# A change to a kernel

A Trainium2 kernel in raw Bass. Each change is traced through the code before it is run; then its result is given, and at the end why.

## The inputs

From the reference program:

~~~python
D_MODEL = 1024
BATCH = 1
SEQ = 2048
DEPTH = 1
DEC_BATCH = 8
DEC_SEQ = 1
PAST_LEN = 16384
PAGE_SIZE = 128
D_POOL = D_MODEL // 2
N_POOL_GROUPS = 4
POOL_GROUP_DIM = D_POOL // N_POOL_GROUPS
POOL_WINDOWS = (2, 4, 8, 16)
POOL_BUF = max(POOL_WINDOWS) - 1
D_SGU = D_MODEL // 2
SGU_HEADS = 4
SGU_HEAD_DIM = D_SGU // SGU_HEADS
CHUNK = 128
D_MIX = D_POOL + D_SGU
D_IN = D_POOL + 2 * D_SGU
N_GROUPS = 4
EXPERTS_PER_GROUP = 8
N_EXPERTS = N_GROUPS * EXPERTS_PER_GROUP
TOP_K_INNER = 2
D_EXPERT = 512
DISPATCH_BLOCK = 128
DEEPNORM_ALPHA = (2.0 * DEPTH) ** 0.25
DEEPNORM_BETA = (8.0 * DEPTH) ** -0.25
LN_EPS = 1e-5
kernel_name = "hymba_pool_sgu_hmoe_deepnorm_adaln_step"
_drawn_inputs = setup_inputs
def setup_inputs(seed: int = 0) -> dict:
    key = jax.random.key(seed)
    ks = jax.random.split(key, 32)
    nrm = lambda k, s, sc: jax.random.normal(k, s, jnp.float32) * sc
    Dm = D_MODEL
    return {
        "x_prompt": nrm(ks[0], (BATCH, SEQ, Dm), 1.0),
        "x_sample": nrm(ks[1], (DEC_BATCH, DEC_SEQ, Dm), 1.0),
        "state_pool": nrm(ks[2], (DEPTH, DEC_BATCH, POOL_BUF, D_POOL), 1.0),
        "c_prompt": nrm(ks[3], (BATCH, Dm), 1.0),
        "c_sample": nrm(ks[4], (DEC_BATCH, Dm), 1.0),
        "w_ada": nrm(ks[5], (DEPTH, Dm, 6 * Dm), 0.1 * Dm ** -0.5),
        "b_ada": nrm(ks[6], (DEPTH, 6 * Dm), 0.01),
        "w_in": nrm(ks[7], (DEPTH, Dm, D_IN), Dm ** -0.5),
        "pool_w": nrm(ks[8], (DEPTH, N_POOL_GROUPS, POOL_GROUP_DIM, POOL_GROUP_DIM), POOL_GROUP_DIM ** -0.5),
        "pool_scale": 1.0 + nrm(ks[9], (DEPTH, D_POOL), 0.1),
        "sgu_norm_g": 1.0 + nrm(ks[10], (DEPTH, D_SGU), 0.1),
        "sgu_w": nrm(ks[11], (DEPTH, SGU_HEADS, CHUNK, CHUNK), CHUNK ** -0.5),
        "sgu_b": 1.0 + nrm(ks[12], (DEPTH, SGU_HEADS, CHUNK), 0.1),
        "w_out": nrm(ks[13], (DEPTH, D_MIX, Dm), DEEPNORM_BETA * D_MIX ** -0.5),
        "ln1_g": 1.0 + nrm(ks[14], (DEPTH, Dm), 0.05),
        "ln1_b": nrm(ks[15], (DEPTH, Dm), 0.02),
        "router_g_w": nrm(ks[16], (DEPTH, Dm, N_GROUPS), Dm ** -0.5),
        "router_g_b": nrm(ks[17], (DEPTH, N_GROUPS), 0.01),
        "router_e_w": nrm(ks[18], (DEPTH, Dm, N_EXPERTS), Dm ** -0.5),
        "router_e_b": nrm(ks[19], (DEPTH, N_EXPERTS), 0.01),
        "exp_w_gate": nrm(ks[20], (DEPTH, N_EXPERTS, Dm, D_EXPERT), Dm ** -0.5),
        "exp_w_up": nrm(ks[21], (DEPTH, N_EXPERTS, Dm, D_EXPERT), Dm ** -0.5),
        "exp_w_down": nrm(ks[22], (DEPTH, N_EXPERTS, D_EXPERT, Dm), DEEPNORM_BETA * D_EXPERT ** -0.5),
        "ln2_g": 1.0 + nrm(ks[23], (DEPTH, Dm), 0.05),
        "ln2_b": nrm(ks[24], (DEPTH, Dm), 0.02),
    }
def setup_inputs(seed=0):
    import zlib
    import numpy as np
    out = dict(_drawn_inputs(seed))
    spreads = {}
    factors = {'b_ada': 3.41, 'router_g_b': 24.829, 'router_e_b': 6.404, 'ln2_b': 2.847}
    for name, (base, spread) in spreads.items():
        noise = np.random.default_rng([zlib.crc32(name.encode()), seed]).standard_normal(out[name].shape)
        drawn = base * np.exp(spread * noise) if base else spread * noise
        out[name] = __import__('jax').numpy.asarray(drawn.astype(out[name].dtype))
    for name, factor in factors.items():
        out[name] = (out[name] * factor).astype(out[name].dtype)
    return out
~~~

## The kernel

This version passes the check below. Parts that the changes do not touch are left out, as marked.

~~~python
import concourse.bass as bass
from concourse import mybir
from contextlib import ExitStack
ALU = mybir.AluOpType
ACT = mybir.ActivationFunctionType
AX_X = mybir.AxisListType.X
F32 = mybir.dt.float32
F32R = mybir.dt.float32r
BF16 = mybir.dt.bfloat16
I32 = mybir.dt.int32
U32 = mybir.dt.uint32
ds = bass.ds
P = 128
BANK = 512
WINDOWS = (2, 4, 8, 16)
# ... lines 16 to 18 left out
class Region:
    def __init__(self, nc, start, end):
        self.nc, self.at, self.end = nc, start, end
    def take(self, name, shape, dtype):
        n = mybir.dt.size(dtype)
        for s in shape[1:]:
            n *= s
        t = self.nc.alloc_sbuf_tensor_at(name, shape, dtype, offset=self.at)
        self.at += (n + 31) // 32 * 32
        assert self.at <= self.end, (name, self.at - self.end)
        return t
class Chain:
    def __init__(self, eng, sem):
        self.eng, self.sem, self.n = eng, sem, 0
    def add(self, ins):
        self.n += 1
        ins.then_inc(self.sem, 1)
    def wait(self):
        self.eng.wait_ge(self.sem, self.n)
    def link(self, ins):
        self.add(ins)
        self.wait()
# ... lines 41 to 45 left out
def hybrid_trunk(nc, x_prompt, x_sample, state_pool, c_prompt, c_sample, w_ada, b_ada, w_in, pool_w, pool_scale,
# ... lines 47 to 49 left out
    SEQ, D = x_prompt.shape[1:]
    NS = x_sample.shape[0]
    NT = SEQ // P
    KD = D // P
    DP = state_pool.shape[3]
    BUF = state_pool.shape[2]
    NG = pool_w.shape[1]
    NH = sgu_w.shape[1]
# ... lines 58 to 62 left out
    NC = NS + 1
# ... lines 64 to 71 left out
    w_out_v = w_out[0].rearrange("(k p) n -> p k n", p=P)
# ... lines 73 to 76 left out
    mod_d = nc.dram_tensor("mod_rows", [NC, 6 * D], F32).ap()
# ... lines 78 to 82 left out
    with ctx:
        sems = []
        def sem(name):
            sems.append(nc.alloc_semaphore(name=name))
            return sems[-1]
# ... lines 88 to 91 left out
        MIX0 = last.end
        W0 = MIX0 + 2 * KD * D * 4 + 64
        W1 = W0 + 3 * KD * FE * 4
        W2 = W1 + 3 * KD * FE * 4
        END = nc.sbuf_usable_end // 32 * 32 - KD * NS * 4
        ident = last.take("ident", [P, P], F32)
        ones = last.take("ones", [P, P], BF16)
        before = last.take("before", [P, P], BF16)
# ... lines 100 to 102 left out
        eps = last.take("eps", [P, 1], F32)
# ... lines 104 to 120 left out
        mixT_s = nc.alloc_sbuf_tensor_at("mixT_s", [P, KD, NS], F32, offset=END)
        ada0 = nc.alloc_sbuf_tensor_at("ada0", [P, KD, 4 * BANK], F32, offset=MIX0)
        r = Region(nc, MIX0, END)
        wi_hi = [r.take(f"wi_hi{k}", [P, 3 * BANK], F32R) for k in range(KD)]
# ... lines 125 to 130 stand in the diff
        w_in_raw = nc.alloc_sbuf_tensor_at("w_in_raw", [P, RING, 3 * BANK], F32, offset=r.at)
        ring_end = r.at + RING * 3 * BANK * 4
# ... lines 133 to 144 stand in the diff
        band0 = r.take("band0", [P, NG, P], F32)
        bandp = r.take("bandp", [P, NG, P], F32)
        vstat = r.take("vstat", [P, NH, 6], F32)
        vmv = r.take("vmv", [P, NH, 2], F32)
        vstd = r.take("vstd", [P, NH], F32)
        vinv = r.take("vinv", [P, NH], F32)
        bt = r.take("bt", [P, NH], F32)
        psc = r.take("psc", [P, NG], F32)
        b0s = r.take("b0s", [P, NH], F32)
        w0s = r.take("w0s", [P, NH], F32)
# ... lines 155 to 166 stand in the diff
        wo_lo = [r.take(f"wo_lo{k}", [P, D], F32R) for k in range(KD)]
        w_out_raw = nc.alloc_sbuf_tensor_at("w_out_raw", [P, KD, D], F32, offset=W0)
        OH0 = END - NTT * 2 * P * 2
        oh_lo = nc.alloc_sbuf_tensor_at("oh_lo", [P, NTT, 2, P], BF16, offset=OH0)
        small = Region(nc, W0 + EARLY * 2 * 2 * FE * 4, OH0)
# ... lines 172 to 195 left out
        std = small.take("std", [P, 1], F32)
        inv = small.take("inv", [P, 1], F32)
# ... lines 198 to 266 left out
        bank = [ps2[i // 2][:, (i % 2) * BANK:(i % 2 + 1) * BANK] for i in range(8)]
        def mod_row(j):
            return mod_d[NS:NS + 1, j * D:(j + 1) * D].partition_broadcast(P)
        def is0(s):
            return isinstance(s, int) and s == 0
# ... lines 272 to 274 left out
        s_ws = sem("sgu_w_loaded")
# ... lines 276 to 279 left out
        s_chp = sem("pool_chain")
        s_chv = sem("vector_chain")
        s_cha = sem("scalar_chain")
# ... lines 283 to 285 left out
        s_wsp = sem("wsT_in_psum")
        s_wsT = sem("wsT_ready")
# ... lines 288 to 293 stand in the diff
                sp.dma_start(c_raw[0:NS, :], c_sample).then_inc(s_c, 16)
# ... lines 295 to 300 stand in the diff
                for j in range(4):
                    sp.dma_start(mod_d[:, j * BANK:(j + 1) * BANK], acc[32 * j:32 * j + NC, 0, :]).then_inc(s_mods, 16)
# ... lines 303 to 306 left out
            def _(act):
                act.dma_start(wst_raw[:, :, :], sgu_w[0].rearrange("h t s -> t h s")).then_inc(s_ws, 16)
                for g in range(NA):
                    for j in range(4):
                        at = (4 * g + j) * BANK
                        act.dma_start(acc[32 * j:32 * j + NC, g, :],
                                      row(b_ada[0, at:at + BANK], NC)).then_inc(s_small, 16)
                act.dma_start(pw[:, :, :], pool_w[0].rearrange("g c d -> c g d")).then_inc(s_small, 16)
# ... lines 315 to 332 left out
                nc.scalar.copy(wsT[:, :, :], bank[1].rearrange("p (h s) -> p h s", s=P)).then_inc(s_wsT, 1)
            @block.gpsimd
            def _(pool):
# ... lines 336 to 343 left out
                ch.add(nc.gpsimd.memset(p_sb[1][:, :], 0.0))
                ch.add(nc.gpsimd.memset(picked[:, NT, :, :], 0.0))
                ch.add(nc.gpsimd.memset(rank[:, NT, :], 0.0))
                ch.add(nc.gpsimd.memset(tops[:, NT, :, :], 0.0))
# ... lines 348 to 354 stand in the diff
                                               base=0, pattern=[[-1, P]], channel_multiplier=1))
                ch.add(nc.gpsimd.affine_select(out=before[:, :], in_=before[:, :], compare_op=ALU.is_gt, fill=0.0,
                                               base=0, pattern=[[1, P]], channel_multiplier=-1))
                for g, w in enumerate(WINDOWS):
# ... lines 359 to 364 left out
                ch.wait()
                pool.sem_inc(s_const, 1)
                pool.wait_ge(s_wsT, 1)
                nc.gpsimd.affine_select(out=wsT[:, :, :], in_=wsT[:, :, :], compare_op=ALU.is_ge, fill=0.0,
                                        base=0, pattern=[[0, NH], [1, P]], channel_multiplier=-1).then_inc(s_const, 1)
# ... lines 370 to 372 left out
            def _(dve):
# ... lines 374 to 376 left out
                for g, w in enumerate(WINDOWS):
                    ch.link(nc.vector.tensor_scalar(invc[:, :], iota[:, :], 1.0, float(w), ALU.add, ALU.min))
                    ch.link(nc.vector.reciprocal(invc[:, :], invc[:, :]))
                    ch.link(nc.vector.tensor_tensor(band0[:, g, :], band[:, g, :], invc[:, :], ALU.mult))
# ... lines 381 to 386 stand in the diff
                    q = slice(32 * j, 32 * j + NC)
                    ch.add(nc.vector.tensor_tensor(acc[q, 0, :], bank[2][q, :], acc[q, 0, :], ALU.add))
                ch.restart()
                dve.sem_inc(s_modr, 1)
# ... lines 391 to 410 left out
        s_sc1r = sem("scale1_ready")
        s_x = [sem(f"x_loaded{i}") for i in range(2)]
        s_adal = [sem(f"ada_loaded{i}") for i in range(2)]
        s_ck = sem("c_tile_ready")
        s_h = sem("h_ready")
        s_hTp = sem("hT_in_psum")
        s_hTh = sem("hT_hi_ready")
        s_hT = sem("hT_ready")
        s_wih = sem("w_in_hi_ready")
        s_wil = sem("w_in_lo_ready")
        s_pp = sem("p_in_psum")
        s_up = sem("u_in_psum")
        s_vp = sem("v_in_psum")
        s_p = sem("p_saved")
        s_u = sem("u_saved")
        s_bd = sem("band_done")
        s_dT = sem("dT_saved")
        s_am = sem("pool_mm_done")
        s_a = sem("a_saved")
        s_var = sem("v_var_ready")
        s_std = sem("v_std_ready")
        s_vn = sem("vn_ready")
        s_z = sem("z_done")
        s_g = sem("g_ready")
        s_gTp = sem("gT_in_psum")
        s_gT = sem("gT_saved")
# ... lines 437 to 449 stand in the diff
        with nc.Block() as block:
            @block.gpsimd
# ... lines 452 to 457 stand in the diff
                    pool.dma_start(mix_d[ds(t * P, P), :], mix_o[:, :, :].rearrange("p k c -> p (k c)")).then_inc(s_mos, 16)
                    for n in range(PER):
# ... lines 460 to 464 left out
            @block.sync
            def _(sp):
# ... lines 467 to 510 stand in the diff
                        pe.wait_ge(s_hT, t)
                    for k in range(KD):
                        ins = nc.tensor.transpose(ps2[0][:, k * P:k * P + rows], h_t[0:rows, k * P:(k + 1) * P],
                                                  ident[0:rows, 0:rows])
                    ins.then_inc(s_hTp, 1)
                def project(t, b, part, out, signal, free, rows=P):
                    if free is not None:
# ... lines 518 to 532 stand in the diff
                        nc.tensor.matmul(bank[5][:, q], p_sb[b][:, q], mats[:, g, :], start=True, stop=False)
                        ins = nc.tensor.matmul(bank[5][:, q], p_sb[1 - b][:, q], bandp[:, g, :], start=False, stop=True)
# ... lines 535 to 541 stand in the diff
                                               start=True, stop=True)
                    ins.then_inc(s_am, 1)
                def gating(t):
                    pe.wait_ge(s_vn, t + 1)
# ... lines 546 to 550 left out
                def g_transposes(t):
                    pe.wait_ge(s_g, t + 1)
                    pe.wait_ge(s_dT, t + 1)
                    for h in range(NH):
                        ins = nc.tensor.transpose(bank[5][:, h * P:(h + 1) * P], g_sb[:, h * P:(h + 1) * P], ident[:, :])
                    ins.then_inc(s_gTp, 1)
                def ada_pair_unit(i, b):
                    pe.wait_ge(s_adal[b], i * 16 + 16)
                    for j in range(4):
                        ins = nc.tensor.matmul(bank[6][32 * j:32 * j + NC, :], cT_k[:, :],
                                               ada_st[b][:, j * BANK:(j + 1) * BANK], start=True, stop=True)
                    ins.then_inc(s_ad, 1)
                def tile(t, b, i):
# ... lines 564 to 585 stand in the diff
                    for b in range(2):
                        tile(i * 2 + b, b, i)
# ... lines 588 to 618 stand in the diff
                def modulate(t, b, rows=P):
                    dve.wait_ge(s_x[b], x_count(t, b))
                    if not (isinstance(t, int) and t == 0):
                        dve.wait_ge(s_hTp, t)
                    ch.link(nc.vector.tensor_tensor(h_t[0:rows, :], x_t[b][0:rows, :], sc1[0:rows, :], ALU.mult))
                    nc.vector.tensor_tensor(h_t[0:rows, :], h_t[0:rows, :], sh1[0:rows, :], ALU.add).then_inc(s_h, 1)
                def split_lo(k):
                    dve.wait_ge(s_wih, k + 1)
                    nc.vector.tensor_tensor(wi_lo[k][:, :], w_in_raw[:, k % RING, :], wi_hi[k][:, :].bitcast(F32),
                                            ALU.subtract).then_inc(s_wil, 1)
                def save_hT_lo(t, b, rows=P):
                    dve.wait_ge(s_hTh, t + 1)
                    nc.vector.tensor_tensor(hT_lo[b][:, :, 0:rows],
                                            ps2[0][:, :].rearrange("p (k t) -> p k t", k=KD)[:, :, 0:rows],
                                            hT_hi[b][:, :, 0:rows].bitcast(F32), ALU.subtract).then_inc(s_hT, 1)
                def x_count(t, b):
                    return (t - b) * 8 + 16
                def save_dT(t):
# ... lines 637 to 639 left out
                    nc.vector.tensor_copy(dT[:, :, :], bank[5].rearrange("p (g t) -> p g t", g=NG)).then_inc(s_dT, 1)
                def gate(t):
                    dve.wait_ge(s_z, t + 1)
                    dve.wait_ge(s_u, t + 1)
                    if not (isinstance(t, int) and t == 0):
                        dve.wait_ge(s_gTp, t)
# ... lines 646 to 649 left out
                    ch.wait()
                    dve.sem_inc(s_g, 1)
                def add_unit(t, b):
                    dve.wait_ge(s_ad, t + 1)
                    for j in range(4):
                        q = slice(32 * j, 32 * j + NC)
# ... lines 656 to 661 stand in the diff
                def head_norm(t, rows=P):
                    dve.wait_ge(s_vp, t + 1)
                    if not (isinstance(t, int) and t == 0):
                        dve.wait_ge(s_z, t)
                    v = bank[4]
                    for h in range(NH):
                        ch.add(nc.vector.bn_stats(vstat[0:rows, h, :], v[0:rows, h * P:(h + 1) * P]))
                    ch.wait()
                    for h in range(NH):
                        ch.add(nc.vector.bn_aggr(vmv[0:rows, h, :], vstat[0:rows, h, :]))
                    ch.wait()
                    dve.sem_inc(s_var, 1)
                    dve.wait_ge(s_std, t + 1)
                    ch.link(nc.vector.reciprocal(vinv[0:rows, :], vstd[0:rows, :]))
                    for h in range(NH):
                        q = slice(h * P, (h + 1) * P)
                        ch.add(nc.vector.tensor_scalar(vn[0:rows, q], v[0:rows, q], vmv[0:rows, h, 0:1],
                                                       vinv[0:rows, h:h + 1], ALU.subtract, ALU.mult))
                    ch.wait()
                    nc.vector.tensor_tensor(vn[0:rows, :], vn[0:rows, :], sg_bc[0:rows, :], ALU.mult).then_inc(s_vn, 1)
                def tile(t, b, i):
                    lead = isinstance(t, int) and t == 0
# ... lines 684 to 697 left out
                    split_lo(k)
                dve.wait_ge(s_sc1, 32)
# ... lines 700 to 708 stand in the diff
                    for b in range(2):
                        tile(i * 2 + b, b, i)
# ... lines 711 to 750 stand in the diff
                ch = Chain(act, s_cha)
                def save_p(t, b, rows=P):
                    act.wait_ge(s_pp, t + 1)
                    if not (isinstance(t, int) and t == 0):
                        act.wait_ge(s_bd, t)
                    nc.scalar.copy(p_sb[b][0:rows, :], bank[2][0:rows, :]).then_inc(s_p, 1)
                def save_u(t, rows=P):
                    act.wait_ge(s_up, t + 1)
                    if not (isinstance(t, int) and t == 0):
                        act.wait_ge(s_g, t)
# ... lines 761 to 774 stand in the diff
                    act.wait_ge(s_gTp, t + 1)
                    nc.scalar.copy(mix_o[:, NG:NG + NH, :], bank[5].rearrange("p (h c) -> p h c", h=NH)).then_inc(s_gT, 1)
                def save_hT(t, b, rows=P):
                    act.wait_ge(s_hTp, t + 1)
                    if not (isinstance(t, int) and t < 2):
                        act.wait_ge(s_vp, t - 1)
                    nc.scalar.copy(hT_hi[b][:, :, 0:rows],
                                   ps2[0][:, :].rearrange("p (k t) -> p k t", k=KD)[:, :, 0:rows]).then_inc(s_hTh, 1)
                def split_hi(k):
                    act.wait_ge(s_win[k % RING], k // RING * 16 + 16)
                    nc.scalar.copy(wi_hi[k][:, :], w_in_raw[:, k % RING, :]).then_inc(s_wih, 1)
                def std_v(t, rows=P):
                    act.wait_ge(s_var, t + 1)
                    nc.scalar.activation(vstd[0:rows, :], vmv[0:rows, :, 1], ACT.Sqrt, bias=eps[0:rows, :]).then_inc(s_std, 1)
                def tile(t, b):
# ... lines 790 to 808 stand in the diff
                    for b in range(2):
# ... lines 810 to 830 stand in the diff
        s_sc2 = sem("scale_rows_ready")
        s_nrow = sem("norm_rows_ready")
# ... lines 833 to 885 left out
        with nc.Block() as block:
            @block.sync
            def _(sp):
# ... lines 889 to 896 stand in the diff
                for t in range(2):
                    sp.dma_start(x_r[t][:, :], xp[t * P:(t + 1) * P, :]).then_inc(s_xr[t], 16)
                sp.wait_ge(s_wol, KD)
                for dst, j in ((g1_s, 2), (sc2_s, 4), (sh2_s, 3)):
                    sp.dma_start(dst[:, :], mod_d[0:NS, j * D:(j + 1) * D]).then_inc(s_bcs, 16)
# ... lines 902 to 926 left out
            def _(pe):
                def project(t, b, units):
                    rows = rows_of(t)
                    if units.start == 0:
                        pe.wait_ge(s_ml, t + 1)
                        if not (isinstance(t, int) and t < 2):
                            pe.wait_ge(s_mixr, t - 1)
                    for k in units:
                        if is0(t):
                            pe.wait_ge(s_wol, k + 1)
                        terms = ((mix_hi, wo_hi), (mix_hi, wo_lo), (mix_lo, wo_hi))
                        for m, (a, w) in enumerate(terms):
                            for n in range(2):
                                q = slice(n * BANK, (n + 1) * BANK)
                                ins = nc.tensor.matmul(ps2[b][0:rows, q], a[b][:, k, 0:rows], w[k][:, q],
                                                       start=(k == 0 and m == 0), stop=(k == KD - 1 and m == 2))
                    if units.stop == KD:
                        ins.then_inc(s_mix, 1)
# ... lines 945 to 1025 left out
            def _(dve):
# ... lines 1027 to 1040 left out
                def moments(t):
# ... lines 1042 to 1134 left out
            def _(act):
# ... lines 1136 to 1143 left out
                def normalise(t):
# ... lines 1145 to 1148 left out
                    nc.scalar.activation(t_r[0:n, :], t_r[0:n, :], ACT.Identity, bias=nb1[0:n, :],
                                         scale=inv[0:n, :]).then_inc(s_nrm, 1)
# ... lines 1151 to 1304 left out
        s_sg = sem("silu_ready")
# ... lines 1306 to 1490 left out
        with nc.Block() as block:
# ... lines 1492 to 1560 left out
            def _(dve):
# ... lines 1562 to 1580 left out
                def scale(t, b):
# ... lines 1582 to 1585 left out
                def moments(t, b):
# ... lines 1587 to 1603 left out
            def _(act):
                ch = Chain(act, s_cha)
                def weights(t, b):
# ... lines 1607 to 1609 left out
                    for m in range(2):
                        ch.add(nc.scalar.activation(dg[b % 2][m][0:n, 0:n], ident[0:n, 0:n], ACT.Copy,
                                                    scale=wt[0:n, ds(t, 1), m:m + 1].rearrange("p a n -> p (a n)")))
                    ch.wait()
                    act.sem_inc(s_dg, 1)
                def norm(t, b):
# ... lines 1616 to 1619 left out
                    nc.scalar.activation(f_b[b][0:n, :], f_b[b][0:n, :], ACT.Identity, bias=nb2[b % 2][0:n, :],
                                         scale=iv2[b % 2][0:n, :]).then_inc(s_nm, 1)
# ... lines 1622 to 1633 left out
def kernel(**inputs):
# ... lines 1635 to 1640 left out
    for name in _INS:
        a = _np.ascontiguousarray(inputs[name])
        arrays[f"in_{name}_dram"] = a
        args.append(nc.dram_tensor(f"in_{name}_dram", a.shape, _mybir.dt.from_np(a.dtype), kind="ExternalInput").ap())
    for i, shape in enumerate(_OUTS):
        args.append(nc.dram_tensor(f"out_{i}_dram", shape, _mybir.dt.float32, kind="ExternalOutput").ap())
# ... lines 1647 to 1649 left out
~~~

## The check

Each version is built for the chip and then run in the instruction-level simulator with its race detector on. The run must end, and the outputs must be finite and agree with the reference within bounds. A version can fail by a data race, a semaphore race, a deadlock, NaN or inf, wrong values, a read of memory that it has not written, or a refusal by the build. The simulator fills memory that was never written with NaN and refuses most reads of bytes that still belong to an earlier tile. The race detector takes semaphore waits and drains, with what follows from them, as order. Queue order serves between TensorE's matmuls and transposes, except in the row-tile case below; on another engine it does not order a compute instruction's write after an earlier compute instruction's read, whatever the distance. It also counts as data races, when nothing orders them, two engines on one PSUM bank and 32-partition quadrant, reads included; two matmuls from different row tiles of one tiling mode into one bank and quadrant; and two Pool instructions in which different Q7 cores both read or both write the same 16 partitions, the cores being counted from each operand's start partition. A wait on an engine's compute instruction covers its earlier compute instructions. Most reads of SBUF or PSUM bytes last written under another tensor's name are refused, padding included.

## Change 1, to the kernel above

~~~diff
--- before.py
+++ after.py
@@ -125,6 +125,7 @@
         wi_lo = [r.take(f"wi_lo{k}", [P, 3 * BANK], F32R) for k in range(KD)]
         x_t = [r.take(f"x_t{i}", [P, D], F32) for i in range(2)]
         h_t = r.take("h_t", [P, D], F32)
+        hT_place = r.at + D * 4
         hT_hi = [r.take(f"hT_hi{i}", [P, KD, P], F32R) for i in range(2)]
         hT_lo = [r.take(f"hT_lo{i}", [P, KD, P], F32R) for i in range(2)]
         RING = KD // 2
@@ -133,12 +134,14 @@
         ada_st = [r.take(f"ada_st{i}", [P, 4 * BANK], F32) for i in range(2)]
         mix_o = r.take("mix_o", [P, KD, P], F32)
         vn = r.take("vn", [P, DP], F32)
+        g_place = r.at
         g_sb = r.take("g_sb", [P, DP], F32)
         assert r.at == ring_end
         sc1 = r.take("sc1", [P, D], F32)
         sh1 = r.take("sh1", [P, D], F32)
         sg_bc = r.take("sg_bc", [P, DP], F32)
         p_sb = [r.take(f"p_sb{i}", [P, DP], F32) for i in range(2)]
+        u_place = r.at
         u_sb = r.take("u_sb", [P, DP], F32)
         dT = r.take("dT", [P, NG, P], F32)
         band = r.take("band", [P, NG, P], F32)
@@ -155,12 +158,28 @@
         wsT = r.take("wsT", [P, NH, P], F32)
         pw = r.take("pw", [P, NG, P], F32)
         invc = r.take("invc", [P, P], F32)
+        z_place = r.at
         zrow = r.take("zrow", [P, D], F32)
         wst_raw = nc.alloc_sbuf_tensor_at("wst_raw", [P, NH, P], F32, offset=MIX0 + KD * 4 * BANK * 4)
         c_raw = nc.alloc_sbuf_tensor_at("c_raw", [NC, D], F32, offset=MIX0 + KD * 4 * BANK * 4 + 4096)
-        r = Region(nc, MIX0, W0)
+        rs = Region(nc, MIX0 + KD * 4 * BANK * 4 + 2 * D * 4, MIX0 + 2 * KD * 3 * BANK * 4)
         hist_len = [w - 1 for w in WINDOWS]
-        hist = [r.take(f"hist{g}", [NS, hist_len[g], P], F32) for g in range(NG)]
+        hist = [rs.take(f"hist{g}", [NS, hist_len[g], P], F32) for g in range(NG)]
+        hsum = r.take("hsum", [NS, DP], F32)
+        p_s = r.take("p_s", [NS, DP], F32)
+        hT_s = [r.take(f"hT_s{i}", [P, KD, NS], F32R) for i in range(2)]
+        dT_s = r.take("dT_s", [P, NG, NS], F32)
+        stat_s = r.take("stat_s", [NS, NH * 10], F32)
+        def place_of(name, t, shape):
+            return nc.alloc_sbuf_tensor_at(name, shape, F32, offset=places[t])
+        places = {"hT_hi1": hT_place, "hT_lo1": hT_place + 2 * D * 4, "x_t1": MIX0 + 2 * KD * 3 * BANK * 4 + D * 4,
+                  "u_dT": u_place, "zrow": z_place, "g_sb": g_place}
+        x_s = place_of("x_s", "hT_hi1", [NS, D])
+        h_s = place_of("h_s", "hT_lo1", [NS, D])
+        sc1_s = place_of("sc1_s", "u_dT", [NS, D])
+        sh1_s = place_of("sh1_s", "x_t1", [NS, D])
+        uv_s = place_of("uv_s", "zrow", [NS, 2, DP])
+        g_s = place_of("g_s", "g_sb", [NS, DP])
         EARLY = 2
         r = Region(nc, MIX0, W0)
         wo_hi = [r.take(f"wo_hi{k}", [P, D], F32R) for k in range(KD)]
@@ -288,6 +307,7 @@
         s_adap = sem("ada_in_psum")
         s_modr = sem("mod_rows_ready")
         s_mods = sem("mod_rows_stored")
+        s_hist = sem("history_loaded")
         with nc.Block() as block:
             @block.sync
             def _(sp):
@@ -295,6 +315,10 @@
                 sp.dma_start(c_raw[NS:NC, :], c_prompt).then_inc(s_c, 16)
                 for k in range(KD):
                     sp.dma_start(ada0[:, k, :], w_ada_v[k, 0]).then_inc(s_ada0[k], 16)
+                    if k == KD // 2:
+                        for g in range(NG):
+                            sp.dma_start(hist[g][:, :, :],
+                                         state_pool[0, :, BUF - hist_len[g]:BUF, g * P:(g + 1) * P]).then_inc(s_hist, 16)
                 for k in range(2):
                     sp.dma_start(w_in_raw[:, k, :], w_in_v[:, k, :]).then_inc(s_win[k], 16)
                 sp.wait_ge(s_modr, 1)
@@ -348,7 +372,6 @@
                 ch.add(nc.gpsimd.memset(top[:, :, :], -BIG))
                 ch.add(nc.gpsimd.memset(seen[:, :], 0.0))
                 ch.add(nc.gpsimd.memset(seen_b[:, :], 0.0))
-                ch.add(nc.gpsimd.memset(zrow[:, :], 0.0))
                 ch.add(nc.gpsimd.memset(eps[:, :], LN_EPS))
                 ch.wait()
                 ch.add(nc.gpsimd.affine_select(out=ident[:, :], in_=ident[:, :], compare_op=ALU.not_equal, fill=1.0,
@@ -381,6 +404,10 @@
                     ch.add(nc.vector.tensor_tensor(band0[:, g, :], band0[:, g, :], ident[:, :], ALU.subtract))
                     ch.add(nc.vector.scalar_tensor_tensor(band[:, g, :], band[:, g, :], 1.0 / w, ident[:, :],
                                                           ALU.mult, ALU.subtract))
+                dve.wait_ge(s_hist, 16 * NG)
+                for g in range(NG):
+                    ch.add(nc.vector.tensor_reduce(hsum[:, g * P:(g + 1) * P],
+                                                   hist[g][:, :, :].rearrange("b w c -> b c w"), AX_X, ALU.add))
                 dve.wait_ge(s_small, 16 * (4 * NA + 10))
                 dve.wait_ge(s_adap, 1)
                 for j in range(4):
@@ -437,13 +464,30 @@
         s_ad = sem("ada_unit_done")
         s_aa = sem("ada_unit_added")
         s_ps = sem("pool_state_stored")
-        s_hist = sem("history_loaded")
-        s_hs = sem("history_used")
-        s_vs = sem("sgu_v_stored")
-        s_sc1s = sem("sample_scale1_loaded")
-        s_sc1sr = sem("sample_scale1_ready")
-        s_smu = sem("sample_g_ready")
+        s_sld = sem("sample_rows_loaded")
+        s_ssc = sem("sample_scale1_ready")
+        s_sh = sem("sample_h_ready")
+        s_shTp = sem("sample_hT_in_psum")
+        s_shTh = sem("sample_hT_hi_ready")
+        s_shT = sem("sample_hT_ready")
+        s_sin = sem("sample_projection_in_psum")
+        s_sp = sem("sample_p_saved")
+        s_su = sem("sample_u_saved")
+        s_svar = sem("sample_v_var_ready")
+        s_sstd = sem("sample_v_std_ready")
+        s_svn = sem("sample_vn_ready")
+        s_sd = sem("sample_d_ready")
+        s_sdp = sem("sample_dT_in_psum")
+        s_sdT = sem("sample_dT_ready")
+        s_sam = sem("sample_pool_mm_done")
+        s_sa = sem("sample_a_saved")
+        s_sg = sem("sample_g_ready")
+        s_sgp = sem("sample_gT_in_psum")
+        s_sgT = sem("sample_gT_saved")
+        s_vs = sem("sample_states_stored")
+        s_wo = [sem(f"w_out_loaded{k}") for k in range(KD // 2)]
         s_zf = sem("spare_blocks_zeroed")
+        s_zr = sem("zero_rows_ready")
         s_mos = sem("mixer_tile_stored")
         PER = (NB - NE) // NT
         xp = x_prompt[0]
@@ -452,6 +496,11 @@
             def _(pool):
                 def zero_block(n):
                     pool.dma_start(ye_d[ds((n + NE) * P, P), :], zrow[:, :]).then_inc(s_zf, 16)
+                pool.wait_ge(s_sgp, 1)
+                pool.wait_ge(s_sg, 1)
+                pool.wait_ge(s_vs, 32)
+                nc.gpsimd.memset(zrow[:, :], 0.0).then_inc(s_zr, 1)
+                pool.wait_ge(s_zr, 1)
                 with pool.Fori(0, NT) as t:
                     pool.wait_ge(s_a, t + 1)
                     pool.wait_ge(s_gT, t + 1)
@@ -467,44 +516,77 @@
                 sp.dma_start(sh1[:, :], mod_row(0)).then_inc(s_sc1, 16)
                 sp.dma_start(sc1[:, :], mod_row(1)).then_inc(s_sc1, 16)
                 sp.dma_start(x_t[0][:, :], xp[0:P, :]).then_inc(s_x[0], 16)
+                sp.dma_start(x_s[:, :], x_sample[:, 0, :]).then_inc(s_sld, 16)
+                sp.dma_start(sh1_s[:, :], mod_d[0:NS, 0:D]).then_inc(s_sld, 16)
+                sp.dma_start(sc1_s[:, :], mod_d[0:NS, D:2 * D]).then_inc(s_sld, 16)
                 for k in range(RING, KD):
                     sp.wait_ge(s_wil, k - RING + 1)
                     sp.dma_start(w_in_raw[:, k - RING, :], w_in_v[:, k, :]).then_inc(s_win[k - RING], 16)
+                sp.wait_ge(s_sh, 1)
                 sp.dma_start(x_t[1][:, :], xp[P:2 * P, :]).then_inc(s_x[1], 16)
                 sp.wait_ge(s_wil, KD)
                 for t in range(2):
                     sp.dma_start(ada_st[t][:, :], w_ada_v[0, 1 + t]).then_inc(s_adal[t], 16)
+                sp.dma_start(pool_sample[0, :, 0:BUF - 1, :], state_pool[0, :, 1:BUF, :]).then_inc(s_ps, 16)
+                sp.wait_ge(s_sp, 1)
+                sp.dma_start(pool_sample[0, :, BUF - 1, :], p_s[:, :]).then_inc(s_vs, 16)
+                sp.wait_ge(s_svn, 1)
+                sp.dma_start(sgu_v[0, :, 0, :], uv_s[:, 1, :]).then_inc(s_vs, 16)
                 with sp.Fori(0, NT // 2 - 1) as i:
                     for b in range(2):
                         sp.wait_ge(s_h, i * 2 + b + 1)
                         sp.dma_start(x_t[b][:, :], xp[ds((i * 2 + b + 2) * P, P), :]).then_inc(s_x[b], 16)
                         sp.wait_ge(s_ad, i * 2 + b + 1)
                         sp.dma_start(ada_st[b][:, :], w_ada_v[ds(i + 1, 1), 1 + b].rearrange("a p n -> p (a n)")).then_inc(s_adal[b], 16)
-                sp.wait_ge(s_h, NT - 1)
-                sp.dma_start(x_t[0][0:NS, :], x_sample[:, 0, :]).then_inc(s_x[0], 16)
-                sp.wait_ge(s_h, NT)
-                sp.dma_start(sh1[0:NS, :], mod_d[0:NS, 0:D]).then_inc(s_sc1s, 16)
-                sp.dma_start(sc1[0:NS, :], mod_d[0:NS, D:2 * D]).then_inc(s_sc1s, 16)
-                sp.wait_ge(s_vp, NT + 1)
-                for g in range(NG):
-                    sp.dma_start(hist[g][:, :, :], state_pool[0, :, BUF - hist_len[g]:BUF, g * P:(g + 1) * P]).then_inc(s_hist, 16)
-                sp.dma_start(pool_sample[0, :, 0:BUF - 1, :], state_pool[0, :, 1:BUF, :]).then_inc(s_ps, 16)
+                sp.wait_ge(s_vp, NT)
+                for k in range(KD // 2):
+                    sp.dma_start(w_out_raw[:, 2 * k:2 * k + 2, :], w_out_v[:, 2 * k:2 * k + 2, :]).then_inc(s_wo[k], 16)
                 sp.wait_ge(s_p, NT)
                 sp.dma_start(pool_prompt[0, 0], p_sb[(NT - 1) % 2][P - BUF:P, :]).then_inc(s_ps, 16)
-                sp.wait_ge(s_p, NT + 1)
-                sp.dma_start(pool_sample[0, :, BUF - 1, :], p_sb[NT % 2][0:NS, :]).then_inc(s_ps, 16)
-                sp.wait_ge(s_vn, NT + 1)
-                sp.dma_start(sgu_v[0, :, 0, :], vn[0:NS, :]).then_inc(s_vs, 16)
                 sp.wait_ge(s_aa, NT)
                 for g in range(1, NA):
                     for j in range(4):
                         at = (4 * g + j) * BANK
                         sp.dma_start(mod_d[:, at:at + BANK], acc[32 * j:32 * j + NC, g, :]).then_inc(s_mods, 16)
                 sp.wait_ge(s_mods, 64 * NA)
-                sp.wait_ge(s_ps, 48)
-                sp.wait_ge(s_vs, 16)
+                sp.wait_ge(s_ps, 32)
             @block.tensor
             def _(pe):
+                def sample_projections():
+                    pe.wait_ge(s_sh, 1)
+                    for k in range(KD):
+                        ins = nc.tensor.transpose(bank[7][:, k * NS:(k + 1) * NS], h_s[:, k * P:(k + 1) * P],
+                                                  ident[0:NS, 0:NS])
+                    ins.then_inc(s_shTp, 1)
+                    pe.wait_ge(s_shT, 1)
+                    for k in range(KD):
+                        pe.wait_ge(s_wil, k + 1)
+                        for m, (a, w) in enumerate(((0, wi_hi), (0, wi_lo), (1, wi_hi))):
+                            for part in range(3):
+                                ins = nc.tensor.matmul(bank[5 + part][0:NS, :], hT_s[a][:, k, :],
+                                                       w[k][:, part * BANK:(part + 1) * BANK],
+                                                       start=(k == 0 and m == 0), stop=(k == KD - 1 and m == 2))
+                    ins.then_inc(s_sin, 1)
+                def sample_d_transposes():
+                    pe.wait_ge(s_sd, 1)
+                    pe.wait_ge(s_sp, 1)
+                    for g in range(NG):
+                        ins = nc.tensor.transpose(bank[5][:, g * NS:(g + 1) * NS], hsum[:, g * P:(g + 1) * P],
+                                                  ident[0:NS, 0:NS])
+                    ins.then_inc(s_sdp, 1)
+                def sample_pool_linear():
+                    pe.wait_ge(s_sdT, 1)
+                    pe.wait_ge(s_svn, 1)
+                    for g in range(NG):
+                        ins = nc.tensor.matmul(bank[7][:, g * NS:(g + 1) * NS], pw[:, g, :], dT_s[:, g, :],
+                                               start=True, stop=True)
+                    ins.then_inc(s_sam, 1)
+                def sample_g_transposes():
+                    pe.wait_ge(s_sg, 1)
+                    for h in range(NH):
+                        ins = nc.tensor.transpose(bank[5][:, (NG + h) * NS:(NG + h + 1) * NS], g_s[:, h * P:(h + 1) * P],
+                                                  ident[0:NS, 0:NS])
+                    ins.then_inc(s_sgp, 1)
                 def h_transposes(t, b, rows=P):
                     pe.wait_ge(s_h, t + 1)
                     if not (isinstance(t, int) and t == 0):
@@ -518,15 +600,15 @@
                         pe.wait_ge(free, t)
                     q = slice(part * BANK, (part + 1) * BANK)
                     for k in range(KD):
-                        if is0(t) and part == 0:
-                            pe.wait_ge(s_wil, k + 1)
                         for m, (a, w) in enumerate(((hT_hi, wi_hi), (hT_hi, wi_lo), (hT_lo, wi_hi))):
                             ins = nc.tensor.matmul(out[0:rows, :], a[b][:, k, 0:rows], w[k][:, q],
                                                    start=(k == 0 and m == 0), stop=(k == KD - 1 and m == 2))
                     ins.then_inc(signal, 1)
                 def bands(t, b, mats):
                     pe.wait_ge(s_p, t + 1)
-                    if not (isinstance(t, int) and t == 0):
+                    if is0(t):
+                        pe.wait_ge(s_sgT, 1)
+                    else:
                         pe.wait_ge(s_gT, t)
                     for g in range(NG):
                         q = slice(g * P, (g + 1) * P)
@@ -535,7 +617,9 @@
                     ins.then_inc(s_bd, 1)
                 def pool_linear(t):
                     pe.wait_ge(s_dT, t + 1)
-                    if not (isinstance(t, int) and t == 0):
+                    if is0(t):
+                        pe.wait_ge(s_sa, 1)
+                    else:
                         pe.wait_ge(s_a, t)
                     for g in range(NG):
                         ins = nc.tensor.matmul(bank[7][:, g * P:(g + 1) * P], pw[:, g, :], dT[:, g, :],
@@ -564,22 +648,29 @@
                     pe.wait_ge(s_hT, t + 1)
                     lead = isinstance(t, int) and t == 0
                     project(t, b, 0, bank[2], s_pp, None if lead else s_p)
-                    if not lead:
+                    if lead:
+                        sample_d_transposes()
+                    else:
                         bands(t - 1, 1 - b, band0 if isinstance(t, int) and t == 1 else band)
                     project(t, b, 1, bank[3], s_up, None if lead else s_u)
-                    if not lead:
+                    if lead:
+                        sample_pool_linear()
+                    else:
                         pool_linear(t - 1)
                         gating(t - 1)
                     if not (isinstance(t, int) and t == NT - 1):
                         h_transposes(t + 1, 1 - b)
                     project(t, b, 2, bank[4], s_vp, None if lead else s_vn)
-                    if not lead:
+                    if lead:
+                        sample_g_transposes()
+                        pe.wait_ge(s_su, 1)
+                    else:
                         g_transposes(t - 1)
-                    if not lead:
                         pe.wait_ge(s_g, t)
                     pe.wait_ge(s_ck, t + 1)
                     ada_pair_unit(i, b)
                 h_transposes(0, 0)
+                sample_projections()
                 tile(0, 0, 0)
                 tile(1, 1, 0)
                 with pe.Fori(1, NT // 2 - 1) as i:
@@ -588,31 +679,9 @@
                 tile(NT - 2, 0, NT // 2 - 1)
                 tile(NT - 1, 1, NT // 2 - 1)
                 bands(NT - 1, 1, band)
-                h_transposes(NT, 0, NS)
                 pool_linear(NT - 1)
                 gating(NT - 1)
                 g_transposes(NT - 1)
-                pe.wait_ge(s_hT, NT + 1)
-                project(NT, 0, 0, bank[2], s_pp, s_p, NS)
-                project(NT, 0, 1, bank[3], s_up, s_u, NS)
-                project(NT, 0, 2, bank[4], s_vp, s_vn, NS)
-                pe.wait_ge(s_gT, NT)
-                pe.wait_ge(s_hs, 1)
-                for g in range(NG):
-                    ins = nc.tensor.transpose(bank[5][:, g * NS:(g + 1) * NS], g_sb[0:NS, g * P:(g + 1) * P],
-                                              ident[0:NS, 0:NS])
-                ins.then_inc(s_bd, 1)
-                pe.wait_ge(s_dT, NT + 1)
-                pe.wait_ge(s_a, NT)
-                for g in range(NG):
-                    ins = nc.tensor.matmul(bank[7][:, g * NS:(g + 1) * NS], pw[:, g, :], dT[:, g, 0:NS],
-                                           start=True, stop=True)
-                ins.then_inc(s_am, 1)
-                pe.wait_ge(s_smu, 1)
-                for h in range(NH):
-                    ins = nc.tensor.transpose(bank[5][:, h * NS:(h + 1) * NS], u_sb[0:NS, h * P:(h + 1) * P],
-                                              ident[0:NS, 0:NS])
-                ins.then_inc(s_gTp, 1)
             @block.vector
             def _(dve):
                 ch = Chain(dve, s_chv)
@@ -656,6 +725,35 @@
                         ch.add(nc.vector.tensor_tensor(acc[q, 1 + b, :], bank[6][q, :], acc[q, 1 + b, :], ALU.add))
                     ch.wait()
                     dve.sem_inc(s_aa, 1)
+                def sample_gating():
+                    stats = stat_s[:, 0:NH * 6].rearrange("p (h n) -> p h n", h=NH)
+                    moments = stat_s[:, NH * 6:NH * 8].rearrange("p (h n) -> p h n", h=NH)
+                    std, inv = stat_s[:, NH * 8:NH * 9], stat_s[:, NH * 9:NH * 10]
+                    v = bank[7]
+                    for h in range(NH):
+                        ch.add(nc.vector.bn_stats(stats[:, h, :], v[0:NS, h * P:(h + 1) * P]))
+                    ch.wait()
+                    for h in range(NH):
+                        ch.add(nc.vector.bn_aggr(moments[:, h, :], stats[:, h, :]))
+                    ch.wait()
+                    dve.sem_inc(s_svar, 1)
+                    dve.wait_ge(s_sstd, 1)
+                    ch.link(nc.vector.reciprocal(inv, std))
+                    for h in range(NH):
+                        q = slice(h * P, (h + 1) * P)
+                        ch.add(nc.vector.tensor_scalar(uv_s[:, 1, q], v[0:NS, q], moments[:, h, 0:1], inv[:, h:h + 1],
+                                                       ALU.subtract, ALU.mult))
+                    ch.wait()
+                    ch.link(nc.vector.tensor_tensor(uv_s[:, 1, :], uv_s[:, 1, :], sg_bc[0:NS, :], ALU.mult))
+                    dve.sem_inc(s_svn, 1)
+                    dve.wait_ge(s_su, 1)
+                    for h in range(NH):
+                        q = slice(h * P, (h + 1) * P)
+                        ch.add(nc.vector.tensor_scalar(g_s[:, q], uv_s[:, 1, q], w0s[0:NS, h:h + 1], b0s[0:NS, h:h + 1],
+                                                       ALU.mult, ALU.add))
+                    ch.wait()
+                    ch.link(nc.vector.tensor_tensor(g_s[:, :], uv_s[:, 0, :], g_s[:, :], ALU.mult))
+                    dve.sem_inc(s_sg, 1)
                 def copy_c(i):
                     nc.vector.tensor_scalar(cT_k[:, :], cT[:, ds(i, 1), :].rearrange("p a c -> p (a c)"), 1.0, None,
                                             ALU.mult).then_inc(s_ck, 1)
@@ -700,9 +798,27 @@
                 nc.vector.tensor_scalar_add(sc1[:, :], sc1[:, :], 1.0).then_inc(s_sc1r, 1)
                 dve.wait_ge(s_sc1r, 1)
                 modulate(0, 0)
+                dve.wait_ge(s_sld, 48)
+                nc.vector.tensor_scalar_add(sc1_s[:, :], sc1_s[:, :], 1.0).then_inc(s_ssc, 1)
+                dve.wait_ge(s_ssc, 1)
+                ch.link(nc.vector.tensor_tensor(h_s[:, :], x_s[:, :], sc1_s[:, :], ALU.mult))
+                nc.vector.tensor_tensor(h_s[:, :], h_s[:, :], sh1_s[:, :], ALU.add).then_inc(s_sh, 1)
                 save_hT_lo(0, 0)
+                dve.wait_ge(s_shTh, 1)
+                nc.vector.tensor_tensor(hT_s[1][:, :, :], bank[7][:, 0:KD * NS].rearrange("p (k c) -> p k c", c=NS),
+                                        hT_s[0][:, :, :].bitcast(F32), ALU.subtract).then_inc(s_shT, 1)
                 for k in range(RING, KD):
                     split_lo(k)
+                dve.wait_ge(s_sp, 1)
+                ch.link(nc.vector.tensor_tensor(hsum[:, :], hsum[:, :], p_s[:, :], ALU.add))
+                for g, w in enumerate(WINDOWS):
+                    q = slice(g * P, (g + 1) * P)
+                    ch.add(nc.vector.scalar_tensor_tensor(hsum[:, q], hsum[:, q], 1.0 / w, p_s[:, q], ALU.mult, ALU.subtract))
+                ch.wait()
+                dve.sem_inc(s_sd, 1)
+                sample_gating()
+                dve.wait_ge(s_sdp, 1)
+                nc.vector.tensor_copy(dT_s[:, :, :], bank[5][:, 0:NG * NS].rearrange("p (g t) -> p g t", g=NG)).then_inc(s_sdT, 1)
                 tile(0, 0, 0)
                 tile(1, 1, 0)
                 with dve.Fori(1, NT // 2 - 1) as i:
@@ -711,40 +827,7 @@
                 tile(NT - 2, 0, NT // 2 - 1)
                 tile(NT - 1, 1, NT // 2 - 1)
                 save_dT(NT - 1)
-                dve.wait_ge(s_sc1s, 32)
-                nc.vector.tensor_scalar_add(sc1[0:NS, :], sc1[0:NS, :], 1.0).then_inc(s_sc1r, 1)
-                dve.wait_ge(s_sc1r, 2)
-                modulate(NT, 0, NS)
-                save_hT_lo(NT, 0, NS)
                 gate(NT - 1)
-                dve.wait_ge(s_hist, 16 * NG)
-                dve.wait_ge(s_gTp, NT)
-                for g in range(NG):
-                    ch.add(nc.vector.tensor_reduce(g_sb[0:NS, g * P:(g + 1) * P],
-                                                   hist[g][:, :, :].rearrange("b w c -> b c w"), AX_X, ALU.add))
-                ch.wait()
-                dve.wait_ge(s_p, NT + 1)
-                p_s = p_sb[NT % 2]
-                ch.link(nc.vector.tensor_tensor(g_sb[0:NS, :], g_sb[0:NS, :], p_s[0:NS, :], ALU.add))
-                for g, w in enumerate(WINDOWS):
-                    q = slice(g * P, (g + 1) * P)
-                    ch.add(nc.vector.scalar_tensor_tensor(g_sb[0:NS, q], g_sb[0:NS, q], 1.0 / w, p_s[0:NS, q],
-                                                          ALU.mult, ALU.subtract))
-                ch.wait()
-                dve.sem_inc(s_hs, 1)
-                dve.wait_ge(s_bd, NT + 1)
-                dve.wait_ge(s_am, NT)
-                nc.vector.tensor_copy(dT[:, :, 0:NS], bank[5][:, 0:NG * NS].rearrange("p (g t) -> p g t", g=NG)).then_inc(s_dT, 1)
-                head_norm(NT, NS)
-                dve.wait_ge(s_vn, NT + 1)
-                dve.wait_ge(s_u, NT + 1)
-                for h in range(NH):
-                    q = slice(h * P, (h + 1) * P)
-                    ch.link(nc.vector.tensor_scalar(h_t[0:NS, q], vn[0:NS, q], w0s[0:NS, h:h + 1], b0s[0:NS, h:h + 1],
-                                                    ALU.mult, ALU.add))
-                    ch.add(nc.vector.tensor_tensor(u_sb[0:NS, q], u_sb[0:NS, q], h_t[0:NS, q], ALU.mult))
-                ch.wait()
-                dve.sem_inc(s_smu, 1)
                 ch.restart()
             @block.scalar
             def _(act):
@@ -761,14 +844,10 @@
                     nc.scalar.copy(u_sb[0:rows, :], bank[3][0:rows, :]).then_inc(s_u, 1)
                 def save_a(t, n=P):
                     act.wait_ge(s_am, t + 1)
-                    if not (isinstance(t, int) and t in (0, NT)):
+                    if not is0(t):
                         act.wait_ge(s_mos, t * 16)
                     for g in range(NG):
-                        if isinstance(t, int) and t == NT:
-                            out = mixT_s[:, g, :]
-                        else:
-                            out = mix_o[:, g, :]
-                        ch.add(nc.scalar.activation(out, bank[7][:, g * n:(g + 1) * n], ACT.Copy, scale=psc[:, g:g + 1]))
+                        ch.add(nc.scalar.activation(mix_o[:, g, :], bank[7][:, g * n:(g + 1) * n], ACT.Copy, scale=psc[:, g:g + 1]))
                     ch.wait()
                     act.sem_inc(s_a, 1)
                 def save_gT(t):
@@ -790,19 +869,39 @@
                     lead = isinstance(t, int) and t == 0
                     save_p(t, b)
                     save_u(t)
-                    if not lead:
+                    if lead:
+                        act.wait_ge(s_sam, 1)
+                        for g in range(NG):
+                            ch.add(nc.scalar.activation(mixT_s[:, g, :], bank[7][:, g * NS:(g + 1) * NS], ACT.Copy,
+                                                        scale=psc[:, g:g + 1]))
+                        ch.wait()
+                        act.sem_inc(s_sa, 1)
+                    else:
                         save_a(t - 1)
                     if not (isinstance(t, int) and t == NT - 1):
                         save_hT(t + 1, 1 - b)
-                    if not lead:
+                    if lead:
+                        act.wait_ge(s_sgp, 1)
+                        nc.scalar.copy(mixT_s[:, NG:NG + NH, :],
+                                       bank[5][:, NG * NS:(NG + NH) * NS].rearrange("p (h c) -> p h c", h=NH)).then_inc(s_sgT, 1)
+                    else:
                         save_gT(t - 1)
                     std_v(t)
                     ch.restart()
                 for k in range(RING):
                     split_hi(k)
                 save_hT(0, 0)
+                act.wait_ge(s_shTp, 1)
+                nc.scalar.copy(hT_s[0][:, :, :], bank[7][:, 0:KD * NS].rearrange("p (k c) -> p k c", c=NS)).then_inc(s_shTh, 1)
                 for k in range(RING, KD):
                     split_hi(k)
+                act.wait_ge(s_sin, 1)
+                nc.scalar.copy(p_s[:, :], bank[5][0:NS, :]).then_inc(s_sp, 1)
+                act.wait_ge(s_svar, 1)
+                nc.scalar.activation(stat_s[:, NH * 8:NH * 9],
+                                     stat_s[:, NH * 6:NH * 8].rearrange("p (h n) -> p h n", h=NH)[:, :, 1],
+                                     ACT.Sqrt, bias=eps[0:NS, :]).then_inc(s_sstd, 1)
+                nc.scalar.copy(uv_s[:, 0, :], bank[6][0:NS, :]).then_inc(s_su, 1)
                 tile(0, 0)
                 tile(1, 1)
                 with act.Fori(1, NT // 2 - 1) as i:
@@ -810,21 +909,11 @@
                         tile(i * 2 + b, b)
                 tile(NT - 2, 0)
                 tile(NT - 1, 1)
-                save_hT(NT, 0, NS)
                 save_a(NT - 1)
                 save_gT(NT - 1)
-                save_p(NT, 0, NS)
-                save_u(NT, NS)
-                std_v(NT, NS)
-                save_a(NT, NS)
-                act.wait_ge(s_gTp, NT + 1)
-                nc.scalar.copy(mixT_s[:, NG:NG + NH, :],
-                               bank[5][:, 0:NH * NS].rearrange("p (h c) -> p h c", h=NH)).then_inc(s_gT, 1)
-                act.wait_ge(s_gT, NT + 1)
                 ch.restart()
-        spent = [s for s in sems if s not in (s_chp, s_chv, s_cha)]
+        spent = [s for s in sems if s not in (s_chp, s_chv, s_cha, *s_wo)]
         s_bc = sem("norm_rows_loaded")
-        s_wo = [sem(f"w_out_loaded{k}") for k in range(KD // 2)]
         s_woh = sem("w_out_hi_ready")
         s_wol = sem("w_out_lo_ready")
         s_g1 = sem("gate_rows_ready")
@@ -889,8 +978,6 @@
                 for t in range(2):
                     sp.dma_start(mix_r[t][:, :, :].rearrange("p k c -> p (k c)"),
                                  mix_d[t * P:(t + 1) * P, :]).then_inc(s_mr[t], 16)
-                for k in range(KD // 2):
-                    sp.dma_start(w_out_raw[:, 2 * k:2 * k + 2, :], w_out_v[:, 2 * k:2 * k + 2, :]).then_inc(s_wo[k], 16)
                 for dst, src in ((g1, mod_row(2)), (sc2, mod_row(4)), (sh2, mod_row(3)),
                                  (lg1, row(ln1_g[0])), (lb1, row(ln1_b[0]))):
                     sp.dma_start(dst[:, :], src).then_inc(s_bc, 16)
~~~

### Trace

1. Hunks in order.
- Layout: `hT_place`, `g_place`, `u_place`, `z_place` recorded. `hist` moves into `rs`; `hsum`, `p_s`, `hT_s`, `dT_s`, `stat_s` are added to `r`; six aliases `x_s`, `h_s`, `sc1_s`, `sh1_s`, `uv_s`, `g_s` are made.
- First block: `hist` loads (`s_hist`), DVE reductions to `hsum`; the `zrow` memset leaves.
- Semaphores: about twenty sample ones; `s_wo` defined earlier.
- Pool: `zrow` memset after `s_sgp`, `s_sg`, `s_vs`.
- Sync: sample loads early, `w_out_raw` loads after `s_vp` 16, sample tail removed.
- PE: sample work on banks 5, 6, 7 before and inside tile 0.
- DVE and ACT: matching sample work; the tail for NT removed.
- Second block: `s_wo` kept out of `spent`; the `w_out_raw` loads removed there.

2. Addresses, relative to MIX0: `wi_hi` 0..49152, `wi_lo` ..98304, `x_t` ..106496, `h_t` ..110592, `hT_hi` ..118784, `hT_lo` ..126976, ring ..151552. `hT_place` is 114688, the start of `hT_hi1`; plus 8192 is 122880, the start of `hT_lo1`. `x_t1` is 102400, as `places` computes. `u_sb` plus `dT` is 4096 bytes, as `sc1_s` needs; `uv_s` fills `zrow` exactly; `g_s` is 2048 bytes over `g_sb`. The additions to `r` are 2048 + 2048 + 512 + 128 + 160 = 4896 bytes, ending near 190048. MIX0 lies in omitted lines, so the total cannot be formed.

3. Does `hist` hit `c_raw` or `ada0`? `rs` starts at 65536 + 8192 = 73728; `c_raw` is 69632..73728. `hist` takes 26 × 512 = 13312 bytes, to 87040. That is `wi_lo` space, first written in the second block. The reduction waits `s_hist` 64, four loads of 16, and `ch.restart()` follows in the first block. No clash.

4. Early sample rows. `x_s`, `sh1_s` and `sc1_s` give `s_sld` 48, and DVE waits 48. The add of one raises `s_ssc`, waited; the product is linked; the final add raises `s_sh`. Is `x_t[1]` loaded over `sh1_s` too soon? `sp.wait_ge(s_sh, 1)` stands before that load, and the increment sits on the last reader. `sc1_s` is overwritten by `save_u(0)`, which waits `s_up`, a PE signal issued after PE waited `s_sh`. That order is complete.

5. Startup cycle? ACT splits k = 0..3, and DVE follows, then `modulate(0, 0)` and `s_sh`. Sync waits `s_wil` 1..4, reloads the ring, then waits `s_sh`; all of these come from DVE work preceding. PE: `s_h`, transposes, `s_sh`, sample transposes into bank 7, `s_shTp`. ACT copies to `hT_s[0]` (`s_shTh`), DVE subtracts (`s_shT`), both before splitting k = 4..7. PE waits `s_shT` first and `s_wil` up to 8 afterwards. No cycle.

6. Banks 5, 6, 7 accumulate three groups, one per bank, each with `start` only at k = 0, m = 0, so no group clears another's bits. Bank 7's transposes have been read by both engines before `s_shT`. After `s_sin`, ACT reads bank 5 (`s_sp`) and bank 6 (`s_su`); DVE waits `s_sp` before reading bank 7, which carries `s_sin`. Three banks, one engine each: no conflict.

7. PE tile 0. `sample_d_transposes` rewrites bank 5 after `s_sp`. `sample_pool_linear` rewrites bank 7 after `s_svn`, which follows the completion of DVE's bank 7 reads, and after `s_sdT`, so bank 5 has been read as well. `sample_g_transposes` writes bank 5 columns 32..63. `pe.wait_ge(s_su, 1)` precedes `ada_pair_unit` on bank 6. In tile 1, `bands(0)` waits `s_sgT` and `pool_linear(0)` waits `s_sa`, the last ACT readers of banks 5 and 7. The Trainium skill makes any two engines on one bank and quadrant an error; each pair here has a semaphore.

8. Tile 0 deadlock? DVE runs hsum, `s_sd`, gating (needs `s_sstd`, `s_su` from ACT, which first needs only `s_sin` and `s_svar`), then `s_sdp`, which PE gives after project 0 and `s_sd`. DVE then enters tile 0 and gives `s_h` 2, which `h_transposes(1)` needs; PE's earlier waits `s_sdT` and `s_svn` are already met. ACT waits `s_pp`, `s_up`, `s_sam`, `s_hTp` 2, `s_sgp`, in PE's issue order. It runs through.

9. Aliases against later owners. `g_s` lies in ring slot 3 (145408..151552). Its write follows `split_lo(7)` on DVE, and queue order would not do; but the `ch.link` on `hsum` waits for a later DVE instruction, which covers that read, while ACT's read is covered by `s_wih` 8. `gate(0)` writes `g_sb` only after `s_z` 1, which PE gives after `sample_g_transposes`. `hT_hi1` and `hT_lo1` are written after `s_hTp` 2, later on PE than the `h_s` reads. All these owners are written whole under their own names before use.

10. `zrow`: `uv_s` is written by ACT and DVE and read by DVE and the `sgu_v` store. `s_sg` covers the engines; `s_vs` 32 needs both stores. The memset then raises `s_zr`, waited before any `zero_block`. One Pool memset on all partitions brings no overlap between cores.

11. `w_out_raw` occupies 65600..98368: most of `wi_lo` and 64 bytes of `x_t[0]`. `s_vp` 16 is raised by the last matmul that reads `wi_lo`; `modulate(14)` read `x_t[0]` before `s_h` 15, which PE has consumed by then. The four two-row loads cover all eight k. `s_wo` stays out of `spent`, so its counts survive to the next block. How omitted lines clear later semaphores cannot be seen.

12. Removed waits. `project` lost its `s_wil` waits; PE waited for all eight in `sample_projections`. `s_ps` 32 matches two stores left; `s_vs` is awaited by Pool. `save_a`, `save_gT` and `gate` end at t = 15, so Pool's waits to 16 are met. `mixT_s` reads by the next block follow `s_sa` and `s_sgT`, which PE waited.

13. Values and operands. Parts 0, 1, 2 are p, u, v in banks 5, 6, 7, used as such; each window sums w − 1 rows plus `p_s`, scales by 1/w and subtracts `p_s`. Each added DVE instruction takes at most one PSUM input, with SBUF inputs at partition 0; Pool touches only SBUF.

14. No failure was found. The riskiest access is the `w_out_raw` load over live `wi_lo`, closed by `sp.wait_ge(s_vp, NT)`; next is `g_s` in the ring, closed by the `hsum` link. Space and semaphore recycling rest on omitted lines. The forecast is a pass.

Verdict before the run: it passes the check (chance of passing: 80 in 100).

### Result

The version passed the check.

## Why change 1 passed

A near version failed with a data race:

~~~text
RaceCondition: Single-core race (core 0)
WRITE(hist0_128) without proper synchronization with prior op WRITE(wst_raw_126) that updates sgu_w_loaded to 16, but this WRITE only waited on sgu_w_loaded >= 0. Both are SDMA packets (numbered per (queue, engine) ring, over the whole run, in the order their producers registered them): prior is packets on HWDGE queue of Activation (qActDynamicHW) engines 0,1,2,3,4,5,6,7,8,9,10,11,12,13,14,15 (#0 on engine 0); current is packets on HWDGE queue of SP (qSPDynamicHW) engines 0,1,2,3,4,5,6,7 (#7 on engine 0): different DMA queues, and nothing but a waited semaphore orders packets across queues. Re [cut]
[cut]
~~~

From that version to this one:

~~~diff
--- before.py
+++ after.py
@@ -163,5 +163,5 @@
         wst_raw = nc.alloc_sbuf_tensor_at("wst_raw", [P, NH, P], F32, offset=MIX0 + KD * 4 * BANK * 4)
         c_raw = nc.alloc_sbuf_tensor_at("c_raw", [NC, D], F32, offset=MIX0 + KD * 4 * BANK * 4 + 4096)
-        rs = Region(nc, MIX0 + KD * 4 * BANK * 4, MIX0 + 2 * KD * 3 * BANK * 4)
+        rs = Region(nc, MIX0 + KD * 4 * BANK * 4 + 2 * D * 4, MIX0 + 2 * KD * 3 * BANK * 4)
         hist_len = [w - 1 for w in WINDOWS]
         hist = [rs.take(f"hist{g}", [NS, hist_len[g], P], F32) for g in range(NG)]
~~~

The early `hist` loads could most easily have broken through their placement. `wst_raw` starts at MIX0 + 65536 and takes 4 × 128 × 4 = 2048 bytes; `c_raw` covers 69632..73728. The line `rs = Region(nc, MIX0 + KD * 4 * BANK * 4 + 2 * D * 4, ...)` starts the history at 65536 + 8192 = 73728. Its 26 × 512 = 13312 bytes end at 87040, within the region's end of 98304.

The near version lacks `+ 2 * D * 4`, so `hist0` covers 65536..66048, inside `wst_raw`. The Activation queue loads `wst_raw` and signals `s_ws`. The SP queue loads `hist0`, and SP has no printed wait on `s_ws` before it. The message names exactly that pair and states the deciding rule: nothing but a waited semaphore orders packets across queues. The Trainium skill agrees that only a completion semaphore orders these two DMAs, which are on different queues.

By the same sums, `hist2` and `hist3` would also have covered `c_raw`; the message does not report that (not run). In the passing version the bytes are disjoint, so no such wait is needed. The later owner of the space, `wi_lo`, is written in the next block. Chip behaviour was not run.

The trace in hindsight. Step 3 decided it: `rs` at 73728 and 13312 bytes are right. It asks only about `c_raw` and `ada0`; the start also clears `wst_raw`, which it does not name.

Step 11 is false in "`s_vp` 16 is raised by the last matmul that reads `wi_lo`": that matmul is the k = 7, m = 2 product of `hT_lo` and `wi_hi`; `wi_lo` is read just before, at m = 1. The order still holds, since matmuls complete in program order. Step 1 is false in "Second block: `s_wo` kept out of `spent`; the `w_out_raw` loads removed there": the block with `sp.wait_ge(s_wol, KD)` is the third printed.

Step 2 is loose in "MIX0 lies in omitted lines": `MIX0 = last.end` is printed, and what is left out is where `last` is defined.

Space in step 2, semaphore recycling in step 11 and whole overwriting of `g_sb` in step 9 rested partly on left-out lines; the pass settles them for the checker.

To carry over. When a load is moved earlier into scratch space, sum the bytes of every buffer live there at that time, including those loaded by another DMA queue, and require either disjoint ranges or waits that cover the other buffer's load and its last reader.
